# A change to a kernel

A Trainium2 kernel in raw Bass. Each change is traced through the code before it is run; then its result is given, and at the end why.

## The inputs

From the reference program:

~~~python
D_MODEL = 1024
BATCH = 1
SEQ = 256
DEPTH = 1
M_HEADS = 4
M_HEAD_DIM = D_MODEL // (2 * M_HEADS)
M_CHUNK = 64
CONV_W = 4
A_HEADS = 8
A_KV_GROUPS = 2
A_HPG = A_HEADS // A_KV_GROUPS
A_HEAD_DIM = D_MODEL // (2 * A_HEADS)
CMP_BLOCK = 32
CMP_STRIDE = 16
SEL_BLOCK = 64
SEL_TOP_N = 16
WINDOW = 512
Q_BLOCK = 128
FORCED_BONUS = 1e3
NUM_BUCKETS = 32
MAX_DISTANCE = 128
N_EXPERTS = 32
TOP_K = 4
D_EXPERT = D_MODEL
SWIGLU_LIMIT = 7.0
SWIGLU_ALPHA = 1.702
EXPERT_ROWS = 128
EPS = 1e-6
D_MIX = M_HEADS * M_HEAD_DIM + A_HEADS * A_HEAD_DIM
SPLIT_SIZES = (
    M_HEADS * M_HEAD_DIM,
    M_HEADS * M_HEAD_DIM,
    M_HEADS * M_HEAD_DIM,
    M_HEADS * M_HEAD_DIM,
    M_HEADS,
    M_HEADS,
    A_HEADS * A_HEAD_DIM,
    A_KV_GROUPS * A_HEAD_DIM,
    A_KV_GROUPS * A_HEAD_DIM,
    A_KV_GROUPS * A_HEAD_DIM,
    A_KV_GROUPS * A_HEAD_DIM,
    A_KV_GROUPS * A_HEAD_DIM,
    A_KV_GROUPS * A_HEAD_DIM,
    A_HEADS * 3,
)
D_IN = sum(SPLIT_SIZES)
DEPTH_2 = 2
def setup_inputs(seed=0):
    out = dict(first_inputs(seed))
    for name, value in second_inputs(seed + 1).items():
        if name != "x":
            out[name + "_2"] = value
    return out
def setup_inputs(seed=0):
    import zlib
    import numpy as np
    out = dict(_drawn_inputs(seed))
    spreads = {}
    factors = {'g_post_ffn': 3.16,
     'pos_cmp_k': 8.0,
     'b_router': 3.717,
     'b_up': 8.0,
     'b_down': 8.0,
     'q_norm_g_2': 8.0,
     'k_norm_g_2': 7.055,
     'lambda_q1_2': 3.279,
     'subln_g_2': 4.251,
     'b_rg_2': 8.0,
     'b_ig_2': 8.0,
     'rec_norm_g_2': 3.858,
     'norm_ffn_g_2': 3.72}
    for name, (base, spread) in spreads.items():
        noise = np.random.default_rng([zlib.crc32(name.encode()), seed]).standard_normal(out[name].shape)
        drawn = base * np.exp(spread * noise) if base else spread * noise
        out[name] = __import__('jax').numpy.asarray(drawn.astype(out[name].dtype))
    for name, factor in factors.items():
        out[name] = (out[name] * factor).astype(out[name].dtype)
    return out
~~~

## The kernel

This version passes the check below. Parts that the changes do not touch are left out, as marked.

~~~python
import math
from contextlib import ExitStack
import numpy as np
import concourse.bass as bass
from concourse import mybir
F32 = mybir.dt.float32
I32 = mybir.dt.int32
ALU = mybir.AluOpType
ACT = mybir.ActivationFunctionType
AX_X = mybir.AxisListType.X
P = 128
D = 1024
CHUNKS = D // P
S = 256
TT = S // P
# ... lines 16 to 19 left out
MH, MD = 4, 128
AH, AG, AD = 8, 2, 64
CMP_BLOCK, CMP_STRIDE = 32, 16
NCMP = (S - CMP_BLOCK) // CMP_STRIDE + 1
# ... lines 24 to 56 left out
    half = BUCKETS // 2
# ... lines 58 to 61 left out
def constants():
    at, width = const_at()
# ... lines 64 to 110 left out
def spread_last(ap, n):
    return ap.unsqueeze(len(ap.shape)).broadcast_to(list(ap.shape) + [n])
# ... lines 113 to 134 left out
SEMS = """consts_in params_in x_in bias_rows_in small_in slab_used
params_turned params_ready x_turned residual_ready trel_made trel_out trel_copied bias_read
cmp_bias_made cmp_bias_ready bias_turned bias_ready
# ... lines 138 to 144 stand in the diff
placed listed list_turned table_ready biases_in gates_turned gates_t steps_v steps_a ada_used cmp_w_in rows_copied c_in c_turned params2_in params2_turned lam_in lam_exp lam_read lam_made lru_log""".split()
PASS_SEMS = """sel_ready hot_ready pg_ready bias_used u_free sig_ready act_ready gathered x_rows
scattered x_copied x_turned pg_turned pg_rows act_turned act_t y_rows acc_done steps""".split()
AGAIN = {
# ... lines 149 to 154 left out
    "gates_made": ("h2_ready", 8), "gates_sig": ("scored", 8), "lru_exp": ("max_ready", 8), "mult_in": ("prob_ready", 8),
    "mult_out": ("prob_scaled", 8), "gelu_in": ("p_turned", 8), "gelu_sig": ("pt_ready", 8), "rec_sq": ("pv_made", 8),
    "rec_mean": ("conv_ready", 4), "rec_root": ("conv_sig", 4), "rec_ready": ("qk_ready", 4), "v_made": ("kcv_ready", 1),
# ... lines 158 to 164 stand in the diff
    "gu_out": ("x1_ready", 8), "down_made": ("y_var", 1), "down_added": ("n2_var", 1), "n_u": None, "f_u": None, "m_part": None, "g_scaled": None, "gate_w_in": None, "gains_in": None,
    "x_out": ("n2_sq", 8), "rows_out": ("n2_summed", 1), "stored": None, "steps2": None, "steps2_a": None,
}
def build(nc, x, c, w_ada, b_ada, g_pre_mix, g_post_mix, g_pre_ffn, g_post_ffn, w_in, b_gates, conv_qk,
# ... lines 169 to 174 left out
    r1, n1 = rows_at(ROWS1, 0)
    r2, n2 = rows_at(ROWS2, n1)
    pos_at = n1 + n2
    n_cols = pos_at + 64
    trel = nc.dram_tensor("bias_by_distance", (AH, 384), F32)
    with ExitStack() as ctx:
        def sb(name, shape, dt=F32, stack=ctx):
            return stack.enter_context(nc.sbuf_tensor(name, shape, dt))
# ... lines 183 to 186 left out
        pb = [ctx.enter_context(nc.psum_tensor(f"bank{i}", [P, 512], F32)) for i in range(8)]
        ring = sb("ring", [P, SLOTS, SLOT])
        cst = sb("cst", [P, cwidth])
        C = {n: cst[:, a:a + w] for n, (a, w) in cat.items()}
        PC = sb("param_cols", [P, n_cols])
        xT = sb("xT", [P, CHUNKS, T2])
        ones = sb("ones", [P, P])
# ... lines 194 to 197 left out
        yT = sb("yT", [P, CHUNKS, T2])
# ... lines 199 to 212 left out
        hv, sqv, yv = hT[:, :, 0:S], sq[:, :, 0:S], yT[:, :, 0:S]
        sc = sb("silu_c", [P, CHUNKS])
        one = ExitStack()
        b1 = lambda name, shape, dt=F32: sb(name, shape, dt, one)
        PR1 = b1("param_rows1", [n1, P])
        PR2 = b1("param_rows2", [n2, P])
# ... lines 219 to 231 left out
        PAIRS_L = CMP_STRIDE // 2
        WCK = in_spare(CMP_BLOCK * AD // 2).rearrange("p (m e) -> p m e", e=AD)
        WCV = in_spare(CMP_BLOCK * AD // 2).rearrange("p (m e) -> p m e", e=AD)
        ZC = in_spare(8 * (3 + S)).rearrange("p (k n) -> p k n", k=8)
        SG = in_spare(4 * S).rearrange("p (a k n) -> p a k n", a=2, k=2)
        KCV = in_spare(2 * S).rearrange("p (k n) -> p k n", k=2)
        KP = in_spare(4 * S).rearrange("p (k a g j m) -> p k a g j m", k=2, a=2, g=AG, m=PAIRS_L)
# ... lines 239 to 242 left out
        CR = b1("c_rows", [CHUNKS, P])
        share = b1("share", [P, 1])
        A1 = b1("A1", [P, CHUNKS])
# ... lines 246 to 252 stand in the diff
        QT = b1("q_nsa", [P, 4, S])
        KD = b1("k_nsa", [P, 4, S])
        VS = b1("v_nsa", [P, 2, TT, P])
        VM = b1("v_mlstm", [P, TT, 512])
        metain = VM[0:META, :, :].rearrange("p t n -> p (t n)")
        SO = b1("sig_o", [P, 4, S])
        KC = b1("k_cmp", [P, 2, NCMP])
# ... lines 260 to 277 stand in the diff
        two = ExitStack()
        b2 = lambda name, shape, dt=F32: sb(name, shape, dt, two)
        E1 = 32 * BLOCKS + 1
# ... lines 281 to 310 left out
        PAIRS = 2 * AH // 2
# ... lines 312 to 321 left out
        N_PARAM, N_PARAM2, N_SMALL = 6 + 4, 9, 3 + 2 + 4
        def sync_block1(sp):
            sp.dma_start(CR[:], c[0].rearrange("(r p) -> r p", p=P)).then_inc(s["c_in"], 16)
            at_ident = cat["ident"][0]
            sp.dma_start(cst[:, at_ident:at_ident + P], consts[:, at_ident:at_ident + P]).then_inc(s["c_in"], 16)
            sp.dma_start(xin[:], x[0].rearrange("(t p) d -> p t d", p=P)).then_inc(s["x_in"], 16)
            sp.dma_start(metain[:], meta_tokens_2).then_inc(s["x_in"], 16)
# ... lines 329 to 332 left out
            for name, src in rows.items():
                a = r1[name]
                sp.dma_start(PR1[a:a + ROWS1[name], :], src).then_inc(s["params_in"], 16)
            for a, src in ((0, pos_cmp_k), (CMP_BLOCK, pos_cmp_v)):
                for half in (0, AD):
                    sp.dma_start(POSR[a:a + CMP_BLOCK, half:half + AD], src[0]).then_inc(s["params_in"], 16)
            sp.dma_start(rbx[0:BUCKETS, :], rel_bias).then_inc(s["bias_rows_in"], 16)
            for n, (kind, j) in enumerate(EARLY):
                if n == 1:
                    sp.dma_start(cst[:, at_ident + P:cwidth], consts[:, at_ident + P:cwidth]).then_inc(s["consts_in"], 16)
                if n >= EARLY_SLOTS:
                    sp.wait_ge(*early_used(n - EARLY_SLOTS))
                sp.dma_start(slab(n % EARLY_SLOTS, CHUNKS, 256), slab_src(kind, j)).then_inc(slot_in[n % EARLY_SLOTS], 16)
        def scalar_loads(act):
# ... lines 347 to 349 left out
            flat = lambda v: v.rearrange("l (r p) -> (l r) p", p=P)
# ... lines 351 to 354 left out
            for name, src in rows.items():
                a = r2[name] - n1
                act.dma_start(PR2[a:a + ROWS2[name], :], src).then_inc(s["params2_in"], 16)
# ... lines 358 to 361 left out
        def gpsimd_block1(pool):
            pool.memset(rbx[BUCKETS:BUCKETS + 1, :], NEG).then_inc(s["const_ready"], 1)
            pool.wait_ge(s["const_ready"], 1)
            pool.memset(ones[:], 1.0).then_inc(s["const_ready"], 1)
            pool.memset(mean_d[:], 1.0 / D).then_inc(s["const_ready"], 1)
            pool.memset(ZC[:, :, 0:3], 0.0).then_inc(s["const_ready"], 1)
            pool.memset(eps[:], EPS).then_inc(s["const_ready"], 1)
            pool.memset(share[:], 1.0 / 32).then_inc(s["const_ready"], 1)
            pool.wait_ge(s["const_ready"], 6)
# ... lines 371 to 377 stand in the diff
            def root(summed, bank, done):
                act.wait_ge(s[summed], 1)
                act.activation(rstd[:, 0:S], bank[:, 0:S], ACT.Sqrt, bias=eps[:]).then_inc(s[done], 1)
# ... lines 381 to 392 left out
            act.activation(TR, pb[5][0:AH, 0:384], ACT.Copy).then_inc(s["trel_copied"], 1)
# ... lines 394 to 403 left out
            ins.then_inc(s["bias_ready"], 1)
# ... lines 405 to 408 left out
            act.wait_ge(s["small_in"], 16 * N_SMALL)
            z_wait(0)
            act.activation(GR[:, 0, :], pb[0][0:MH, 0:S], ACT.Identity, bias=BG[:, 0:1])
# ... lines 412 to 417 stand in the diff
                    act.wait_ge(s["qk_ready"], j - 1)
                act.activation(SG[:, j % 2, :, :], CV[:, 2 * j:2 * j + 2, :], ACT.Sigmoid).then_inc(s["conv_sig"], 1)
            for j in range(4):
# ... lines 421 to 423 left out
                act.activation(ZC[:, 2 * j:2 * j + 2, 3:3 + S], pair(2 + j), ACT.Copy).then_inc(s["z_out"], 1)
            z_wait(6)
            act.activation(KCV[:], pair(6), ACT.Copy).then_inc(s["z_out"], 1)
            conv_sigmoid(0)
            z_wait(7)
            act.activation(QT[:, 0:2, :], pair(7), ACT.Copy, scale=AD ** -0.5).then_inc(s["z_out"], 1)
            z_wait(8)
            act.activation(QT[:, 2:4, :], pair(8), ACT.Copy, scale=AD ** -0.5).then_inc(s["z_out"], 1)
            conv_sigmoid(1)
            for br in range(2):
                z_wait(9 + br)
# ... lines 435 to 438 left out
                act.activation(VS[:, br, :, :], bank[:, S:2 * S].rearrange("p (t n) -> p t n", t=2), ACT.Copy)\
                   .then_inc(s["z_out"], 1)
            conv_sigmoid(2)
            act.wait_ge(s["cmp_made"], 1)
            for half in range(2):
                act.activation(KC[AD * half:AD * half + AD, :, :], pb[5][0:AD, 0:AG * NCMP].rearrange("e (g j) -> e g j", g=AG), ACT.Copy)
# ... lines 445 to 470 stand in the diff
                    u, rows = 2 * p + side, prob_rows(p, side)
                    act.activation(rows[:, 0:P], rows[:, 0:P], ACT.Exp, bias=NM[:, u, 0:1], scale=-1.0, accum_out=SM[:, u, 0:1])
                    ins = act.activation(rows[:, P:384], rows[:, P:384], ACT.Exp, bias=NM[:, u, 1:2], scale=-1.0, accum_out=SM[:, u, 1:2])
                ins.then_inc(s["prob_ready"], 1)
            def pair_copy(p):
                act.wait_ge(s["p_turned"], p + 1)
                if p >= 2:
                    act.wait_ge(s["pv_made"], p - 1)
# ... lines 479 to 483 left out
            def heads_out(c):
                act.wait_ge(s["pv_made"], 2 * c + 2)
                act.activation(yv[:, 4 + c, :], pb[4 + c % 2][:, 0:S], ACT.Copy).then_inc(s["ya_ready"], 1)
# ... lines 487 to 492 left out
            act.wait_ge(s["ym_ready"], 4)
            act.wait_ge(s["pv_made"], PAIRS)
# ... lines 495 to 497 left out
            for j in range(4):
                act.wait_ge(s["y_made"], j + 1)
                act.activation(hv[:, 2 * j:2 * j + 2, :], pb[j][:].rearrange("p (k n) -> p k n", k=2), ACT.Copy).then_inc(s["y_out"], 1)
            root("y_summed", pb[7], "y_var")
            root("n2_summed", pb[5], "n2_var")
            for b in range(4):
                act.wait_ge(s["h2_turned"], b + 1)
                act.activation(h2[:, b // 2, 512 * (b % 2):512 * (b % 2) + 512], pb[b][:], ACT.Copy).then_inc(s["h2_rows"], 1)
            act.wait_ge(s["logit_exp_in"], 1)
            act.activation(RW[:, 4, :, :], RW[:, 3, :, :], ACT.Exp).then_inc(s["logit_exp"], 1)
            act.wait_ge(q1["gathered"], 1)
            act.activation(xrow[:], pb[3][:], ACT.Copy).then_inc(q1["x_copied"], 1)
# ... lines 510 to 513 left out
            act.activation(lam_sum[:, 1:2], lam_sum[:, 0:1], ACT.Exp).then_inc(s["lam_exp"], 1)
            st(act.activation(lru_c[:, 1, :], lru_c[:, 0, :], ACT.Exp))
            act.activation(lru_c[:, 2, :], lru_c[:, 1, :], ACT.Ln, bias=ones[:, 0:1]).then_inc(s["lru_log"], 1)
            act.wait_ge(s["gates_turned"], 1)
            act.activation(gtT[:], pb[5][0:E, 0:S], ACT.Copy).then_inc(s["gates_t"], 1)
        def vector_block1(dve):
            st = Steps(dve, s["steps_v"])
            tt, ts, stt = dve.tensor_tensor, dve.tensor_scalar, dve.scalar_tensor_tensor
            pc = lambda name, n: PC[:, r1[name]:r1[name] + n]
            def modulation_rows(p):
                if p < 4:
                    dve.wait_ge(s["ada_used"], 2 * p + 2)
                    dve.tensor_copy(MR[:, p % 2, :], pb[mod_bank(p)][:]).then_inc(s["rows_copied"], 1)
                    return
                if p >= 6:
                    dve.wait_ge(s["ada_cols"], p - 5)
                n = [EARLY_AT["ada", 2 * p + half] for half in range(2)]
                w = [slab(m % EARLY_SLOTS, CHUNKS, 256) for m in n]
                for m in n:
                    dve.wait_ge(slot_in[m % EARLY_SLOTS], 16 * (m // EARLY_SLOTS + 1))
                for k in range(CHUNKS):
                    for half in range(2):
                        acc = MR[:, p % 2, 256 * half:256 * half + 256]
                        if k:
                            ins = stt(acc, w[half][:, k, :], sc[:, k:k + 1], acc, ALU.mult, ALU.add)
                        else:
                            ins = ts(acc, w[half][:, k, :], sc[:, k:k + 1], None, ALU.mult)
                        if k == CHUNKS - 1:
                            ins.then_inc(s["ada_used"], 1)
                    if k < CHUNKS - 1:
                        st(ins)
# ... lines 545 to 549 left out
            dve.reciprocal(rstd[:, 0:S], rstd[:, 0:S]).then_inc(s["rstd_ready"], 1)
# ... lines 551 to 553 left out
            dve.tensor_copy(PC[:, pos_at:n_cols], pb[4][:, n1:n1 + 64]).then_inc(s["params_ready"], 1)
# ... lines 555 to 561 left out
            dve.wait_ge(s["params_ready"], 1)
# ... lines 563 to 566 left out
            for k in range(CHUNKS):
                ts(hv[:, k, :], sqv[:, k, :], A1[:, k:k + 1], mod[:, k:k + 1], ALU.mult, ALU.add).then_inc(s["h_ready"], 1)
            def conv(j):
                dve.wait_ge(s["z_out"], 3 + j)
# ... lines 571 to 580 left out
                ins.then_inc(s["conv_ready"], 1)
            def silu(j):
# ... lines 583 to 590 stand in the diff
            modulation_rows(5)
            dve.wait_ge(s["z_out"], 7)
# ... lines 593 to 603 left out
            modulation_rows(6)
            silu(1)
# ... lines 606 to 664 stand in the diff
            st(ts(CM[:, 0, :], CM[:, 0, :], -1.0e29, None, ALU.max))
            tt(CL[:], CL[:], spread_last(CM[:, 0, :], NCMP), ALU.subtract).then_inc(s["cmp_logit"], 1)
            dve.wait_ge(s["cmp_exp"], 1)
# ... lines 668 to 670 left out
            for par in range(2):
                gate = GA[:].rearrange("p q (hh par b) -> p par q hh b", par=2, b=3)[:, par, :, :, 0]
                ins = tt(CM[:, 3, 8 * par:8 * par + 8].rearrange("p (q hh) -> p q hh", q=2),
# ... lines 674 to 679 stand in the diff
                    dve.wait_ge(s["p_turned"], p - 2)
                for side, h in enumerate(heads_of(p)):
# ... lines 682 to 685 left out
            def pair_scale(p):
                br = p % 2
# ... lines 688 to 694 left out
                for side in range(2):
                    u, rows = 2 * p + side, prob_rows(p, side)
                    ts(rows[:, 0:P], rows[:, 0:P], SM[:, u, 0:1], None, ALU.mult)
# ... lines 698 to 703 stand in the diff
                if p + 2 < PAIRS:
                    pair_logits(p + 2)
            modulation_rows(10)
            modulation_rows(11)
            for j in range(4):
                dve.wait_ge(s["y_out"], j + 1)
                part = hv[:, 2 * j:2 * j + 2, :]
                tt(sqv[:, 2 * j:2 * j + 2, :], part, part, ALU.mult).then_inc(s["sq_y_ready"], 1)
# ... lines 712 to 715 left out
            stt(A2[:], mod[:, 32:40], 1.0, pc("g_pre_ffn", CHUNKS), ALU.add, ALU.mult).then_inc(s["mod_ready"], 1)
# ... lines 717 to 722 left out
            for k in range(CHUNKS):
                stt(xv[:, k, :], sqv[:, k, :], gt1[:, k:k + 1], xv[:, k, :], ALU.mult, ALU.add).then_inc(s["x1_ready"], 1)
# ... lines 725 to 730 left out
            for k in range(CHUNKS):
                ts(hv[:, k, :], sqv[:, k, :], A2[:, k:k + 1], mod[:, 24 + k:25 + k], ALU.mult, ALU.add).then_inc(s["h2_ready"], 1)
# ... lines 733 to 738 left out
            tt(RW[:, 3, :, :], LG[:], spread_last(V8[:, :, 0], E), ALU.subtract).then_inc(s["logit_exp_in"], 1)
# ... lines 740 to 810 left out
        def tensor_block1(pe):
            mm, tp = pe.matmul, pe.transpose
            ident = C["ident"]
# ... lines 814 to 870 left out
            pe.wait_ge(s["params_ready"], 1)
# ... lines 872 to 882 left out
            def unit(u):
                if u >= 4:
                    pe.wait_ge(s["z_out"], u - 3)
                return pb[u % 4]
            def columns(dst, w, first=False):
                for k in range(CHUNKS):
                    if first:
                        pe.wait_ge(s["h_ready"], k + 1)
# ... lines 891 to 896 left out
            pe.wait_ge(s["bias_ready"], 1)
            pe.wait_ge(s["small_in"], 16 * N_SMALL)
            columns(unit(0)[0:MH, 0:S], lambda k: wg[:, k, 0:4], first=True)
            columns(pb[0][0:MH, S:2 * S], lambda k: wg[:, k, 4:8]).then_inc(s["z_made"], 1)
# ... lines 901 to 903 left out
            def column_unit(u, j):
                w = arrive(EARLY_AT["w_in", j])
                bank = unit(u)
                for m in range(2):
                    ins = columns(bank[:, S * m:S * m + S], lambda k: w[:, k, P * m:P * m + P])
                ins.then_inc(s["z_made"], 1)
            def next_pair(j):
                if j in PAIR_AFTER:
# ... lines 912 to 920 stand in the diff
                columns(bank[:, 0:S], lambda k: w[:, k, 0:P])
                for t in range(TT):
# ... lines 923 to 1000 stand in the diff
                    for side, h in enumerate(heads_of(p)):
                        dst = score_bank(p, side)[:, 0:P] if q.start == 0 else score_bank(p, side)[:, P:384]
                        ins = mm(dst, QT[half(h), h // 2, q], KD[half(h), 2 * br + h // 4, keys], start=True, stop=True)
# ... lines 1004 to 1009 stand in the diff
                    for b in range(3):
                        ins = tp(pb[2 + side][:, P * b:P * b + P], prob_rows(p, side)[:, P * b:P * b + P], ident)
# ... lines 1012 to 1017 stand in the diff
                v = slice(AD * (c // 2), AD * (c // 2) + AD)
                out = [pb[4 + c % 2][half(h), :] for h in heads_of(p)]
# ... lines 1020 to 1022 left out
                for side in range(2):
                    ins = mm(out[side][:, P:S], VS[:, br, 1, v], pts[side][:, S:384], start=False, stop=False)
                if br:
# ... lines 1026 to 1034 stand in the diff
                    scores(p + 2)
                turn(p)
                if p >= 1:
# ... lines 1038 to 1080 left out
            mm(pb[7][:, 2 * E:3 * E], ones[:], m1, start=False, stop=True).then_inc(s["placed"], 1)
# ... lines 1082 to 1094 left out
        def sync_experts(sp):
            for j in FIRST:
                if j < EARLY_SLOTS:
                    sp.wait_ge(*early_used(max(n for n in range(N_EARLY) if n % EARLY_SLOTS == j)))
# ... lines 1099 to 1104 stand in the diff
            with sp.Fori(1, E) as e:
                before = sp.value_load(table[0:1, 2, bass.ds(e - 1, 1)], min_val=1, max_val=ITEMS)
                for j in range(EXPERT_SLABS):
                    sp.wait_ge(expert_used, EXPERT_SLABS * before + (j + 1))
                    dst, src = expert_slab(e, j)
                    sp.dma_start(dst, src).then_inc(slot_in[j], 16)
        def tensor_pass(pe, q):
            mm, tp, ident = pe.matmul, pe.transpose, C["ident"]
# ... lines 1113 to 1231 left out
        def vector_pass(dve, q, count):
            ts = dve.tensor_scalar
# ... lines 1234 to 1289 left out
        part = lambda i: flat_fa[:, 1100 + 4 * T2 * i:1100 + 4 * T2 * (i + 1)].rearrange("p (k n) -> p k n", k=4)
# ... lines 1291 to 1366 left out
        def tensor_block2(pe):
            mm, tp, ident = pe.matmul, pe.transpose, C["ident"]
# ... lines 1369 to 1382 left out
            for l in range(L2):
# ... lines 1384 to 1444 left out
                for k in range(CHUNKS):
                    for g, w in enumerate((*w_q, *w_k)):
                        ins = mm(pb[0][32 * g:32 * g + 32, 0:256], hT[:, k, S - META:T2], w[:, k, :], start=(k == 0), stop=(k == CHUNKS - 1),
                                 skip_group_check=True)
# ... lines 1449 to 1501 left out
                if l == 0:
                    for c, bank in enumerate((3, 6)):
                        r = slice(HD2 * c, HD2 * c + HD2)
                        for h in range(H2):
                            ins = mm(pb[bank][32 * h:32 * h + 32, 0:META], QT2[r, h, S - META:T2], KT2[r, h, S:T2], start=True, stop=True,
                                     skip_group_check=True)
# ... lines 1508 to 1516 left out
                for k in range(CHUNKS):
                    for g in range(2):
                        ins = mm(pb[6][32 * g:32 * g + META, 0:256], hT[:, k, S:T2], w_v[g][:, k, :], start=(k == 0), stop=(k == CHUNKS - 1),
                                 skip_group_check=True)
# ... lines 1521 to 1782 left out
        def vector_block2(dve):
            tt, ts, stt = dve.tensor_tensor, dve.tensor_scalar, dve.scalar_tensor_tensor
# ... lines 1785 to 1989 left out
        block = ctx.enter_context(nc.Block())
# ... lines 1991 to 2039 left out
~~~

## The check

Each version is built for the chip and then run in the instruction-level simulator with its race detector on. The run must end, and the outputs must be finite and agree with the reference within bounds. A version can fail by a data race, a semaphore race, a deadlock, NaN or inf, wrong values, a read of memory that it has not written, or a refusal by the build. The simulator fills memory that was never written with NaN and refuses most reads of bytes that still belong to an earlier tile. The race detector takes semaphore waits and drains, with what follows from them, as order. Queue order serves between TensorE's matmuls and transposes, except in the row-tile case below; on another engine it does not order a compute instruction's write after an earlier compute instruction's read, whatever the distance. It also counts as data races, when nothing orders them, two engines on one PSUM bank and 32-partition quadrant, reads included; two matmuls from different row tiles of one tiling mode into one bank and quadrant; and two Pool instructions in which different Q7 cores both read or both write the same 16 partitions, the cores being counted from each operand's start partition. A wait on an engine's compute instruction covers its earlier compute instructions. Most reads of SBUF or PSUM bytes last written under another tensor's name are refused, padding included.

## Change 1, to the kernel above

~~~diff
--- before.py
+++ after.py
@@ -138,7 +138,7 @@
 sq_ready norm_summed rstd_ready c_sig c_silu ada_made ada_cols params2_read ada_rest_made mod_ready h_ready h2_ready
 z_made z_out conv_ready conv_sig qk_ready kcv_ready cmp_made cmp_out const_ready
 gate_abs gate_log rows_ready a_turned a_ready rows_spread decay_in decay_ready decay_masked
-floor_ready qk_made w_ready num_made ym_ready
+floor_ready qk_made w_ready den_made num_made row_scaled head_turned ym_ready
 cmp_scored cmp_logit cmp_exp cmp_prob cmp_turned cmp_pt scored max_ready prob_ready prob_scaled
 p_turned pt_ready pv_made ya_ready y_made y_out sq_y_ready y_summed x1_ready
 var_ready y_var n2_var n2_sq n2_summed h2_turned h2_rows routed logits_ready logit_exp_in logit_exp gates_ready
@@ -158,7 +158,7 @@
     "v_out": ("cmp_made", 1), "scored2": ("cmp_out", 1), "max2": ("gate_abs", 1), "prob2": ("rows_ready", 1),
     "mixed2": ("a_turned", 1), "turned2": ("a_ready", 1), "at2": ("gate_log", 1), "o2_made": ("rows_spread", 4),
     "tail_scored": ("decay_in", 4), "tail_max": ("decay_ready", 4), "tail_prob": ("decay_masked", 4),
-    "tail_mixed": ("floor_ready", 4), "tail_turned": ("qk_made", 4), "tail_t": ("w_ready", 4), "o2_tail": ("num_made", 4),
+    "tail_mixed": ("floor_ready", 1), "tail_turned": ("qk_made", 4), "tail_t": ("w_ready", 4), "o2_tail": ("num_made", 4),
     "o2_root": ("ym_ready", 4), "o2_rows": ("cmp_scored", 1), "o2_turned": ("cmp_logit", 1), "att_ready": ("cmp_exp", 1),
     "out2_made": ("cmp_prob", 1), "out2_added": ("cmp_turned", 1), "f_sq": ("cmp_pt", 1), "f_summed": ("ya_ready", 4),
     "f_root": ("y_made", 4), "f_h": ("y_out", 4), "gu_made": ("sq_y_ready", 4), "g_sig": ("y_summed", 1),
@@ -246,7 +246,7 @@
         GR = b1("gate_rows", [MH, 2, S])
         GW = b1("gate_work", [MH, 6, S])
         MM = b1("max_rows", [MH, 2, S])
-        aC = b1("a_cols", [P, 2 * MH])
+        aC = b1("a_cols", [P, 4 * MH])
         GA = b1("branch_gates", [P, TT, 24])
         CV = b1("conv_out", [P, 8, S])
         GB = CV
@@ -260,18 +260,19 @@
         VC = b1("v_cmp", [NCMP, 2, AD])
         idle_h = hT[:].rearrange("p k n -> p (k n)")
         idle_s = sq[:].rearrange("p k n -> p (k n)")
-        two_of = lambda flat, a, n: flat[:, a:a + 2 * n].rearrange("p (b n) -> p b n", b=2)
         DE = b1("decay", [P, 2, 384])
-        WT = two_of(idle_h, 0, 384)
+        DE4 = idle_s[:, 0:4 * 384].rearrange("p (h n) -> p h n", h=MH)
         PT = idle_h[:, 0:4 * 384].rearrange("p (b n) -> p b n", b=4)
-        EN = two_of(idle_s, 0, S)
-        DD = two_of(idle_s, 512, S)
+        FL = idle_s[:, 1600:1600 + 2 * MH]
+        ND = idle_s[:, 1632:1632 + 2 * MH]
+        head_bank = lambda h: pb[(0, 5, 6, 7)[h]]
+        YR = lambda h: yT[:, 4 + h, 0:S]
         PR01 = idle_s[:, 0:4 * 384].rearrange("p (b n) -> p b n", b=4)
         prob_rows = lambda pair, side: DE[:, side, :] if pair % 3 == 2 else PR01[:, 2 * (pair % 3) + side, :]
         CL = idle_s[:, 1792:1792 + 16 * NCMP].rearrange("p (a i) -> p a i", a=16)
-        CM = idle_h[:, 1536:1600].rearrange("p (a i) -> p a i", a=4)
+        CM = idle_s[:, 1536:1600].rearrange("p (a i) -> p a i", a=4)
         TR = idle_h[0:AH, 0:384]
-        PTC = CV[0:NCMP, :, :]
+        PTC = ZC[:].rearrange("p k n -> p (k n)")[0:NCMP, 0:8 * S].rearrange("p (h n) -> p h n", h=AH)
         NM = b1("neg_max", [P, 16, 2])
         SM = b1("prob_sum", [P, 16, 2])
         one.close()
@@ -371,7 +372,7 @@
             pool.wait_ge(s["consts_in"], 16)
             for h in range(MH):
                 pool.wait_ge(s["decay_ready"], h + 1)
-                blocks = DE[:, h % 2, 0:384].rearrange("p (b j) -> p b j", b=3)[:, 0:3:2, :]
+                blocks = DE4[:, h, :].rearrange("p (b j) -> p b j", b=3)[:, 0:3:2, :]
                 pool.tensor_tensor(blocks, blocks, spread(C["causal"], 2), ALU.mult).then_inc(s["decay_masked"], 1)
         def scalar_block1(act):
             st = Steps(act, s["steps_a"])
@@ -412,6 +413,9 @@
             act.activation(GR[:, 1, :], pb[0][0:MH, S:2 * S], ACT.Identity, bias=BG[:, 1:2]).then_inc(s["z_out"], 1)
             z_wait(1)
             act.activation(GA[:], pb[1][:, 0:48].rearrange("p (t n) -> p t n", t=2), ACT.Sigmoid).then_inc(s["z_out"], 1)
+            act.wait_ge(s["gate_abs"], 1)
+            st(act.activation(GW[:, 1, :], GW[:, 0, :], ACT.Exp))
+            act.activation(GW[:, 2, :], GW[:, 1, :], ACT.Ln, bias=ones[0:MH, 0:1]).then_inc(s["gate_log"], 1)
             def conv_sigmoid(j):
                 act.wait_ge(s["conv_ready"], j + 1)
                 if j >= 2:
@@ -445,26 +449,30 @@
             for g in range(AG):
                 ins = act.activation(VC[:, g, :], pb[6][32 * g:32 * g + NCMP, 0:AD], ACT.Copy)
             ins.then_inc(s["cmp_out"], 1)
-            for j in range(2):
+            def decay_exp(h):
+                act.wait_ge(s["decay_in"], h + 1)
+                act.activation(DE4[:, h, :], DE4[:, h, :], ACT.Exp, scale=-1.0).then_inc(s["decay_ready"], 1)
+            def value_rows(j):
                 z_wait(11 + j)
                 act.activation(VM[:, :, 256 * j:256 * j + 256], pair(11 + j), ACT.Copy).then_inc(s["z_out"], 1)
+            act.wait_ge(s["a_ready"], 1)
+            act.activation(FL, aC[:, 2 * MH:4 * MH], ACT.Exp, scale=-1.0).then_inc(s["floor_ready"], 1)
+            decay_exp(0)
+            decay_exp(1)
+            value_rows(0)
+            decay_exp(2)
+            decay_exp(3)
+            act.wait_ge(s["cmp_logit"], 1)
+            act.activation(CL[:], CL[:], ACT.Exp).then_inc(s["cmp_exp"], 1)
+            value_rows(1)
             conv_sigmoid(3)
+            act.wait_ge(s["cmp_turned"], 1)
+            for g in range(4):
+                ins = act.activation(PTC[:, 2 * g:2 * g + 2, :], pb[7][32 * g:32 * g + NCMP, :].rearrange("p (h n) -> p h n", h=2), ACT.Copy)
+            ins.then_inc(s["cmp_pt"], 1)
             for j in range(2):
                 z_wait(13 + j)
                 act.activation(SO[:, 2 * j:2 * j + 2, :], pair(13 + j), ACT.Sigmoid).then_inc(s["z_out"], 1)
-            act.wait_ge(s["gate_abs"], 1)
-            st(act.activation(GW[:, 1, :], GW[:, 0, :], ACT.Exp))
-            act.activation(GW[:, 2, :], GW[:, 1, :], ACT.Ln, bias=ones[0:MH, 0:1]).then_inc(s["gate_log"], 1)
-            for h in range(MH):
-                act.wait_ge(s["decay_in"], h + 1)
-                act.activation(DE[:, h % 2, :], DE[:, h % 2, :], ACT.Exp, scale=-1.0).then_inc(s["decay_ready"], 1)
-                act.activation(EN[:, h % 2, :], pb[h][:, S:2 * S], ACT.Exp, scale=-1.0).then_inc(s["floor_ready"], 1)
-            act.wait_ge(s["cmp_logit"], 1)
-            act.activation(CL[:], CL[:], ACT.Exp).then_inc(s["cmp_exp"], 1)
-            act.wait_ge(s["cmp_turned"], 1)
-            for b in range(4):
-                ins = act.activation(PTC[:, 2 * b:2 * b + 2, :], pb[b][0:NCMP, :].rearrange("p (h n) -> p h n", h=2), ACT.Copy)
-            ins.then_inc(s["cmp_pt"], 1)
             def pair_exp(p):
                 act.wait_ge(s["max_ready"], p + 1)
                 for side in range(2):
@@ -583,8 +591,22 @@
                 dve.wait_ge(s["conv_sig"], j + 1)
                 dve.wait_ge(s["conv_ready"], j + 1)
                 tt(CV[:, 2 * j:2 * j + 2, :], CV[:, 2 * j:2 * j + 2, :], SG[:, j % 2, :, :], ALU.mult).then_inc(s["qk_ready"], 1)
+            f, ig = GR[:, 1, :], GR[:, 0, :]
+            dve.wait_ge(s["z_out"], 1)
+            stt(GW[:, 0, :], f, -1.0, f, ALU.mult, ALU.min).then_inc(s["gate_abs"], 1)
+            dve.wait_ge(s["gate_log"], 1)
+            st(stt(GW[:, 3, :], f, 0.0, GW[:, 2, :], ALU.min, ALU.subtract))
+            row1 = ones[0:MH, 0:1].broadcast_to([MH, S])
+            st(dve.tensor_tensor_scan(GW[:, 4, :], row1, GW[:, 3, :], 0.0, ALU.mult, ALU.add))
+            st(tt(GW[:, 5, :], ig, GW[:, 4, :], ALU.subtract))
+            st(dve.tensor_tensor_scan(MM[:, 0, :], row1, GW[:, 5, :], -3.0e38, ALU.mult, ALU.max))
+            tt(MM[:, 1, :], MM[:, 0, :], GW[:, 4, :], ALU.add).then_inc(s["rows_ready"], 1)
             conv(0)
             conv(1)
+            dve.wait_ge(s["a_turned"], 1)
+            dve.tensor_copy(aC[:], pb[6][:, 0:4 * MH]).then_inc(s["a_ready"], 1)
+            dve.wait_ge(s["params2_turned"], 1)
+            dve.tensor_copy(PC[:, n1:pos_at], pb[5][:, 0:n2]).then_inc(s["params2_read"], 1)
             modulation_rows(4)
             conv(2)
             conv(3)
@@ -606,59 +628,36 @@
             modulation_rows(7)
             silu(2)
             modulation_rows(8)
-            f, ig = GR[:, 1, :], GR[:, 0, :]
-            st(stt(GW[:, 0, :], f, -1.0, f, ALU.mult, ALU.min))
-            dve.sem_inc(s["gate_abs"], 1)
-            modulation_rows(9)
-            silu(3)
-            dve.wait_ge(s["gate_log"], 1)
-            st(stt(GW[:, 3, :], f, 0.0, GW[:, 2, :], ALU.min, ALU.subtract))
-            row1 = ones[0:MH, 0:1].broadcast_to([MH, S])
-            st(dve.tensor_tensor_scan(GW[:, 4, :], row1, GW[:, 3, :], 0.0, ALU.mult, ALU.add))
-            st(tt(GW[:, 5, :], ig, GW[:, 4, :], ALU.subtract))
-            st(dve.tensor_tensor_scan(MM[:, 0, :], row1, GW[:, 5, :], -3.0e38, ALU.mult, ALU.max))
-            tt(MM[:, 1, :], MM[:, 0, :], GW[:, 4, :], ALU.add).then_inc(s["rows_ready"], 1)
-            dve.wait_ge(s["a_turned"], 1)
-            dve.tensor_copy(aC[:], pb[6][:, 0:2 * MH]).then_inc(s["a_ready"], 1)
-            dve.wait_ge(s["a_ready"], 1)
-            dve.wait_ge(s["params2_turned"], 1)
-            dve.tensor_copy(PC[:, n1:pos_at], pb[5][:, 0:n2]).then_inc(s["params2_read"], 1)
             def decay(h):
-                dve.wait_ge(s["rows_spread"], h + 1)
-                if h >= 2:
-                    dve.wait_ge(s["w_ready"], h - 1)
-                ts(DE[:, h % 2, 0:S], pb[h][:, 0:S], aC[:, h:h + 1], 0.0, ALU.subtract, ALU.max)
-                ts(DE[:, h % 2, S:384], pb[h][:, P:S], aC[:, MH + h:MH + h + 1], 0.0, ALU.subtract, ALU.max)\
+                dve.wait_ge(s["rows_spread"], 2 * (h // 2) + 2)
+                if h == 0:
+                    dve.wait_ge(s["a_ready"], 1)
+                    dve.wait_ge(s["h_ready"], CHUNKS)
+                a = S * (h % 2)
+                ts(DE4[:, h, 0:S], pb[7][:, a:a + S], aC[:, h:h + 1], 0.0, ALU.subtract, ALU.max)
+                ts(DE4[:, h, S:384], pb[7][:, a + P:a + S], aC[:, MH + h:MH + h + 1], 0.0, ALU.subtract, ALU.max)\
                     .then_inc(s["decay_in"], 1)
             def weights(h):
                 dve.wait_ge(s["qk_made"], h + 1)
                 dve.wait_ge(s["decay_masked"], h + 1)
-                if h >= 2:
-                    dve.wait_ge(s["num_made"], h - 1)
-                stt(WT[:, h % 2, :], pb[4 + h % 2][:, 0:384], MD ** -0.5, DE[:, h % 2, :], ALU.mult, ALU.mult)\
-                    .then_inc(s["w_ready"], 1)
+                stt(DE4[:, h, :], head_bank(h)[:, 0:384], MD ** -0.5, DE4[:, h, :], ALU.mult, ALU.mult).then_inc(s["w_ready"], 1)
+            def scale_rows(h):
+                dve.wait_ge(s["num_made"], h + 1)
+                tt(YR(h).rearrange("p (t n) -> p t n", t=TT), head_bank(h)[:, 0:S].rearrange("p (t n) -> p t n", t=TT),
+                   spread_last(ND[:, h:2 * MH:MH], P), ALU.mult).then_inc(s["row_scaled"], 1)
             def head_out(h):
-                dve.wait_ge(s["num_made"], h + 1)
-                dve.wait_ge(s["floor_ready"], h + 1)
-                bank = pb[6 + h % 2]
-                dd = DD[:, h % 2, :]
-                st(stt(dd, bank[:, S:2 * S], -1.0, EN[:, h % 2, :], ALU.mult, ALU.max))
-                st(tt(dd, bank[:, S:2 * S], dd, ALU.max))
-                st(dve.reciprocal(dd, dd))
-                st(tt(dd, dd, SO[:, h, :], ALU.mult))
-                tt(yv[:, h, :], bank[:, 0:S], dd, ALU.mult).then_inc(s["ym_ready"], 1)
+                dve.wait_ge(s["head_turned"], h + 1)
+                dve.wait_ge(s["z_out"], 14 + h // 2)
+                bank = pb[(3, 5)[h // 2]]
+                tt(yv[:, h, :], bank[:, S * (h % 2):S * (h % 2) + S], SO[:, h, :], ALU.mult).then_inc(s["ym_ready"], 1)
             decay(0)
             decay(1)
-            weights(0)
-            for h in range(MH):
-                if h + 1 < MH:
-                    weights(h + 1)
-                head_out(h)
-                if h + 2 < MH:
-                    decay(h + 2)
+            modulation_rows(9)
+            decay(2)
+            decay(3)
             dve.wait_ge(s["cmp_scored"], 1)
             for par in range(2):
-                ins = tt(CL[:, 8 * par:8 * par + 8, :], pb[par][:, 0:120].rearrange("p (a i) -> p a i", i=NCMP),
+                ins = tt(CL[:, 8 * par:8 * par + 8, :], pb[5 + par][:, 0:120].rearrange("p (a i) -> p a i", i=NCMP),
                          CB[:, 120 * par:120 * par + 120].rearrange("p (a i) -> p a i", i=NCMP), ALU.add)
             st(ins)
             st(dve.tensor_reduce(CM[:, 0, :], CL[:], AX_X, ALU.max))
@@ -674,6 +673,16 @@
                          CM[:, 2, 8 * par:8 * par + 8].rearrange("p (q hh) -> p q hh", q=2), gate, ALU.mult)
             st(ins)
             tt(CL[:], CL[:], spread_last(CM[:, 3, :], NCMP), ALU.mult).then_inc(s["cmp_prob"], 1)
+            silu(3)
+            for h in range(MH):
+                weights(h)
+            dve.wait_ge(s["den_made"], 1)
+            dve.wait_ge(s["floor_ready"], 1)
+            st(stt(ND, pb[3][:, 0:2 * MH], -1.0, FL, ALU.mult, ALU.max))
+            st(tt(ND, pb[3][:, 0:2 * MH], ND, ALU.max))
+            st(dve.reciprocal(ND, ND))
+            for h in range(MH):
+                scale_rows(h)
             def pair_logits(p):
                 dve.wait_ge(s["scored"], p + 1)
                 if p >= 3:
@@ -698,6 +707,8 @@
                     ins = ts(rows[:, P:384], rows[:, P:384], SM[:, u, 1:2], None, ALU.mult)
                 ins.then_inc(s["prob_scaled"], 1)
             pair_logits(0)
+            for h in range(MH):
+                head_out(h)
             pair_logits(1)
             for p in range(PAIRS):
                 pair_scale(p)
@@ -912,9 +923,74 @@
                     p = 4 + PAIR_AFTER.index(j)
                     if p > 4:
                         modulation_columns(p - 1)
+            def turn_gate_rows():
+                pe.wait_ge(s["rows_ready"], 1)
+                pe.wait_ge(s["bias_ready"], 1)
+                for t in range(TT):
+                    tp(pb[6][:, MH * t:MH * t + MH], GW[:, 5, P * t:P * t + P], ident[0:MH, 0:MH])
+                    ins = tp(pb[6][:, 2 * MH + MH * t:2 * MH + MH * t + MH], MM[:, 1, P * t:P * t + P], ident[0:MH, 0:MH])
+                ins.then_inc(s["a_turned"], 1)
+                pe.wait_ge(s["params2_in"], 16 * N_PARAM2)
+                tp(pb[5][:, 0:n2], PR2[:], ident[0:n2, 0:n2]).then_inc(s["params2_turned"], 1)
+            def spread_rows(h):
+                if h:
+                    pe.wait_ge(s["decay_in"], h)
+                for m in (h, h + 1):
+                    mm(pb[7][:, S * (m % 2):S * (m % 2) + S], C["pick"][0:MH, P * m:P * m + P], MM[:, 0, :], start=True, stop=True)\
+                        .then_inc(s["rows_spread"], 1)
+            half = lambda h: slice(AD * (h % 2), AD * (h % 2) + AD)
+            def cmp_scores():
+                pe.wait_ge(s["cmp_out"], 1)
+                pe.wait_ge(s["z_out"], 9)
+                for h in range(AH):
+                    for t in range(TT):
+                        a = NCMP * (4 * t + h // 2)
+                        ins = mm(pb[5 + h % 2][:, a:a + NCMP], QT[half(h), h // 2, P * t:P * t + P], KC[half(h), h // 4, :], start=True, stop=True)
+                ins.then_inc(s["cmp_scored"], 1)
+            def turn_cmp():
+                pe.wait_ge(s["cmp_prob"], 1)
+                for side in range(2):
+                    for t in range(TT):
+                        for c in range(4):
+                            g, a = 32 * c, S * side + P * t
+                            ins = mm(pb[7][g:g + NCMP, a:a + P], CL[:, 8 * side + 4 * t + c, :], ident, start=True, stop=True,
+                                     skip_group_check=True)
+                ins.then_inc(s["cmp_turned"], 1)
+            def qk(h):
+                if h == 0:
+                    pe.wait_ge(s["z_out"], 13)
+                    pe.wait_ge(s["cmp_logit"], 1)
+                if h == 3:
+                    pe.wait_ge(s["cmp_pt"], 1)
+                bank = head_bank(h)
+                mm(bank[:, 0:S], CV[:, 4 + h, 0:P], CV[:, h, :], start=True, stop=True)
+                mm(bank[:, S:384], CV[:, 4 + h, P:S], CV[:, h, P:S], start=True, stop=True).then_inc(s["qk_made"], 1)
+            def rows_by_weights(h, out0, out1, value, width):
+                w = DE4[:, h, :]
+                mm(out0, w[:, 0:P], value(0), start=True, stop=True)
+                mm(out1, w[:, P:S], value(0), start=True, stop=False)
+                return mm(out1, w[:, S:384], value(1), start=False, stop=True)
+            def denominators():
+                pe.wait_ge(s["z_out"], 12)
+                pe.wait_ge(s["w_ready"], MH)
+                for h in range(MH):
+                    ins = rows_by_weights(h, pb[3][:, h:h + 1], pb[3][:, MH + h:MH + h + 1], lambda t: ones[:, 0:1], 1)
+                ins.then_inc(s["den_made"], 1)
+            def numerators(h):
+                pe.wait_ge(s["w_ready"], h + 1)
+                rows_by_weights(h, head_bank(h)[:, 0:P], head_bank(h)[:, P:S], lambda t: VM[:, t, P * h:P * h + P], P).then_inc(s["num_made"], 1)
+            def turn_head(h):
+                pe.wait_ge(s["row_scaled"], h + 1)
+                bank = pb[(3, 5)[h // 2]]
+                for t in range(TT):
+                    a = S * (h % 2) + P * t
+                    ins = tp(bank[:, a:a + P], YR(h)[:, P * t:P * t + P], ident)
+                ins.then_inc(s["head_turned"], 1)
             for j in range(7):
                 column_unit(2 + j, j)
                 next_pair(j)
+                if j == 0:
+                    turn_gate_rows()
             for br in range(2):
                 w = arrive(EARLY_AT["w_in", 7 + br])
                 bank = unit(9 + br)
@@ -923,78 +999,48 @@
                     ins = rows(bank[:, S + P * t:S + P * t + P], lambda k: w[:, k, P:2 * P], t)
                 ins.then_inc(s["z_made"], 1)
                 next_pair(7 + br)
+            spread_rows(0)
+            pe.wait_ge(s["a_ready"], 1)
+            pe.wait_ge(s["params2_read"], 1)
             pe.wait_ge(s["kcv_ready"], 1)
             pe.wait_ge(s["cmp_w_in"], 16 * 2)
-            for half in range(2):
+            for part in range(2):
                 for m in range(PAIRS_L):
-                    i = PAIRS_L * half + m
-                    block = KP[:, :, half, :, half:half + NCMP, m]
+                    i = PAIRS_L * part + m
+                    block = KP[:, :, part, :, part:part + NCMP, m]
                     mm(pb[5][0:AD, 0:AG * NCMP], WCK[:, i, :], block[:, 0, :, :], start=(i == 0), stop=(i == CMP_STRIDE - 1))
                     for g in range(AG):
                         ins = mm(pb[6][32 * g:32 * g + NCMP, 0:AD], block[:, 1, g, :], WCV[:, i, :], start=(i == 0), stop=(i == CMP_STRIDE - 1),
                                  skip_group_check=True)
             ins.then_inc(s["cmp_made"], 1)
-            for j in range(2):
+            def value_unit(j):
                 w = arrive(EARLY_AT["w_in", 9 + j])
                 bank = unit(11 + j)
                 for t in range(TT):
                     ins = rows(bank[:, S * t:S * t + S], lambda k: w[:, k, :], t)
                 ins.then_inc(s["z_made"], 1)
                 next_pair(9 + j)
-            for j in range(2):
-                column_unit(13 + j, 11 + j)
-                next_pair(11 + j)
-            pe.wait_ge(s["params2_in"], 16 * N_PARAM2)
-            pe.wait_ge(s["cmp_out"], 1)
-            tp(pb[5][:, 0:n2], PR2[:], ident[0:n2, 0:n2]).then_inc(s["params2_turned"], 1)
-            pe.wait_ge(s["rows_ready"], 1)
-            pe.wait_ge(s["params_ready"], 1)
-            for t in range(TT):
-                ins = tp(pb[6][:, MH * t:MH * t + MH], GW[:, 5, P * t:P * t + P], ident[0:MH, 0:MH])
-            ins.then_inc(s["a_turned"], 1)
-            pe.wait_ge(s["z_out"], 15)
+            value_unit(0)
+            spread_rows(2)
+            cmp_scores()
+            value_unit(1)
+            turn_cmp()
+            column_unit(13, 11)
+            next_pair(11)
+            pe.wait_ge(s["qk_ready"], 4)
             for h in range(MH):
-                mm(pb[h][:], C["pick"][0:MH, P * h:P * h + P], MM[:].rearrange("h a n -> h (a n)"), start=True, stop=True)\
-                    .then_inc(s["rows_spread"], 1)
-            pe.wait_ge(s["qk_ready"], 4)
-            pe.wait_ge(s["a_ready"], 1)
-            def qk(h):
-                if h >= 2:
-                    pe.wait_ge(s["w_ready"], h - 1)
-                bank = pb[4 + h % 2]
-                mm(bank[:, 0:S], CV[:, 4 + h, 0:P], CV[:, h, :], start=True, stop=True)
-                mm(bank[:, S:384], CV[:, 4 + h, P:S], CV[:, h, P:S], start=True, stop=True).then_inc(s["qk_made"], 1)
-            def numden(h):
-                pe.wait_ge(s["w_ready"], h + 1)
-                if h >= 2:
-                    pe.wait_ge(s["ym_ready"], h - 1)
-                bank, w = pb[6 + h % 2], WT[:, h % 2, :]
-                mm(bank[:, 0:S], VM[:, 0, P * h:P * h + P], w[:, 0:S], start=True, stop=False)
-                mm(bank[:, P:S], VM[:, 1, P * h:P * h + P], w[:, S:384], start=False, stop=True)
-                mm(bank[:, S:2 * S], ones[:], w[:, 0:S], start=True, stop=False)
-                mm(bank[:, S + P:2 * S], ones[:], w[:, S:384], start=False, stop=True).then_inc(s["num_made"], 1)
-            pe.wait_ge(s["cmp_out"], 1)
-            pe.wait_ge(s["params2_read"], 1)
-            qk(0)
+                qk(h)
+            column_unit(14, 12)
+            next_pair(12)
+            denominators()
             for h in range(MH):
-                if h + 1 < MH:
-                    qk(h + 1)
-                numden(h)
-            pe.wait_ge(s["floor_ready"], 4)
-            pe.wait_ge(s["decay_in"], 4)
-            half = lambda h: slice(AD * (h % 2), AD * (h % 2) + AD)
-            for h in range(AH):
-                for t in range(TT):
-                    a = NCMP * (4 * t + h // 2)
-                    ins = mm(pb[h % 2][:, a:a + NCMP], QT[half(h), h // 2, P * t:P * t + P], KC[half(h), h // 4, :], start=True, stop=True)
-            ins.then_inc(s["cmp_scored"], 1)
-            pe.wait_ge(s["cmp_prob"], 1)
-            for h in range(AH):
-                for t in range(TT):
-                    ins = tp(pb[h // 2][0:NCMP, S * (h % 2) + P * t:S * (h % 2) + P * t + P], CL[:, 8 * (h % 2) + 4 * t + h // 2, :], ident)
-            ins.then_inc(s["cmp_turned"], 1)
+                numerators(h)
             def scores(p):
                 br = p % 2
+                if p == 0:
+                    pe.wait_ge(s["row_scaled"], 1)
+                if p == 1:
+                    pe.wait_ge(s["row_scaled"], MH)
                 if p >= 2:
                     pe.wait_ge(s["max_ready"], p - 1)
                 for q, keys in ((slice(0, P), slice(0, P)), (slice(P, S), slice(0, S))):
@@ -1004,6 +1050,9 @@
                 ins.then_inc(s["scored"], 1)
             def turn(p):
                 pe.wait_ge(s["prob_scaled"], p + 1)
+                if p == 0:
+                    pe.wait_ge(s["z_out"], 15)
+                    pe.wait_ge(s["ym_ready"], 2)
                 if p >= 1:
                     pe.wait_ge(s["pt_ready"], p)
                 for side in range(2):
@@ -1012,6 +1061,8 @@
                 ins.then_inc(s["p_turned"], 1)
             def values(p):
                 br, c = p % 2, p // 2
+                if br == 0 and c == 1:
+                    pe.wait_ge(s["ym_ready"], MH)
                 if br == 0 and c >= 2:
                     pe.wait_ge(s["ya_ready"], c - 1)
                 pe.wait_ge(s["pt_ready"], p + 1)
@@ -1026,9 +1077,10 @@
                     for side, h in enumerate(heads_of(p)):
                         ins = mm(out[side][:, 0:S], VC[:, h // 4, :], PTC[:, h, :], start=False, stop=True)
                 ins.then_inc(s["pv_made"], 1)
-            pe.wait_ge(s["cmp_pt"], 1)
-            pe.wait_ge(s["ym_ready"], 4)
+            pe.wait_ge(s["z_out"], 14)
             scores(0)
+            for h in range(MH):
+                turn_head(h)
             scores(1)
             for p in range(PAIRS):
                 if p + 2 < PAIRS:
@@ -1099,6 +1151,7 @@
                 elif j == EARLY_SLOTS:
                     sp.wait_ge(s["qk_ready"], 4)
                     sp.wait_ge(s["cmp_out"], 1)
+                    sp.wait_ge(s["pv_made"], PAIRS)
                 dst, src = expert_slab(0, j)
                 sp.dma_start(dst, src).then_inc(slot_in[j], 16)
             sp.wait_ge(s["table_ready"], 1)
~~~

### Trace

1. The hunks in order.
 - Semaphores `den_made`, `row_scaled` and `head_turned` are added. `AGAIN` takes `floor_ready` at 1 instead of 4.
 - `aC` grows to 16 columns.
 - `DE4`, `FL`, `ND` and `CM` go into `idle_s`; `PTC` goes into `ZC`; `YR` is `yT` chunks 4..7; `head_bank` is banks 0, 5, 6, 7.
 - Pool masks `DE4`.
 - ScalarE: the gate Exp/Ln moves early, `FL` replaces `EN`, and decay, value, compression and sigmoid work is reordered.
 - VectorE: the gate scan moves before `conv(0)`; decay is done in pairs from bank 7; then come compressed scores, weights, `ND`, `scale_rows`, and `head_out` after `pair_logits(0)`.
 - TensorE: `turn_gate_rows`, `spread_rows`, `cmp_scores`, `turn_cmp`, `qk`, `denominators`, `numerators`, `turn_head`, and new waits in `scores`, `turn` and `values`.
 - SP: a `pv_made` wait comes before the spare slabs are loaded.

2. Semaphore bases. `floor_ready` is now incremented once, by the single `FL` activation, so base 1 agrees. `qk_made`, `w_ready`, `num_made`, `rows_spread`, `decay_in` and `decay_ready` still reach 4, and `gate_abs` and `a_ready` reach 1. The bases hold.

3. Overlays in `idle_s`. `DE4` is 0..1535, `CM` 1536..1599, `FL` 1600..1607, `ND` 1632..1639 and `CL` 1792..2031, all disjoint. Could `DE4` overwrite `sqv` while it is still read? `decay(0)` waits `h_ready` at `CHUNKS`, so no. `FL` is written by ScalarE after `a_ready`, which VectorE raises after its `h_ready` instructions. `PR01` shares 0..1535 with `DE4`, but `pair_logits(0)` follows four `scale_rows`, the last waiting `num_made` at 4, so TensorE has finished reading the weights.

4. `PTC` in `ZC` needs 2048 of 2072 columns. ScalarE writes it after `cmp_turned`, which follows `cmp_prob`, hence after every VectorE `conv`. Its last reader is `values`, and the expert load over that spare space now waits `pv_made` at `PAIRS`. Closed.

5. Gate chain. ScalarE reaches `gate_abs` after `z_out` 2. VectorE needs `z_out` 1, then `gate_log`. TensorE waits `rows_ready` only after unit 2, and nothing before `rows_ready` needs unit 3. Then `a_turned` and `params2_turned` are met before VectorE's copies, and `cmp_made`'s banks 5 and 6 wait `a_ready` and `params2_read`. No cycle appears in the printed lines. `modulation_columns` and `PAIR_AFTER` are left out, so the `ada_cols` waits cannot be run here.

6. Decay through bank 7. `spread_rows(0)` writes m = 0 at columns 0..255 and m = 1 at 256..511, giving `rows_spread` 2. Could VectorE read one half while TensorE writes the other? `decay(0)` waits `2 * (h // 2) + 2` = 2, so both halves are done. `spread_rows(2)` waits `decay_in` 2 before rewriting, and `decay(2)` waits 4. The bank never has both engines in it. `turn_cmp` writes bank 7 after `cmp_prob`, later than `decay(3)`.

7. Compressed branch. `cmp_scores` writes banks 5 and 6 after `cmp_out`, one row tile per bank because rows and bank both follow `h % 2`. `turn_cmp` fills the four quadrants of bank 7 from full 128-row operands, so there is one row tile. Head 2c+side sits in quadrant c, columns S·side, which matches `PTC[:, 2 * g:2 * g + 2, :]`. `qk(0)` waits `cmp_logit` and `z_out` 13, releasing banks 5, 6 and 0; `qk(3)` waits `cmp_pt`, releasing bank 7.

8. Weights and sums. `weights(h)` waits `qk_made` and `decay_masked`. `denominators` waits `w_ready` 4 and `z_out` 12 (unit 11, bank 3). For h = 0 it writes column 0, then column 4 in two matmuls. The start on column 4 clears the bank's written-bits, but column 0 is already complete and its data stays, as the Trainium skill's PSUM page says. `numerators(h)` reuses the bank that `weights(h)` has read. `FL` has columns t·4+h from `aC[:, 8:16]`, the same order as `ND`, and `ND[:, h:8:4]` picks both tiles. The values follow the old formula transposed.

9. `turn_head` and `head_out`. TensorE runs, with no wait on `head_out`:
 `pe.wait_ge(s["row_scaled"], h + 1)`, `bank = pb[(3, 5)[h // 2]]`, two transposes at `S * (h % 2) + P * t`, then `head_turned`.
 For h = 0 the target is bank 3, columns 0..255, `head_turned` 1. For h = 1 it is bank 3, columns 256..511, `head_turned` 2. For h = 2 and 3 it is bank 5, both halves.
 VectorE runs `dve.wait_ge(s["head_turned"], h + 1)` and `dve.wait_ge(s["z_out"], 14 + h // 2)`, then reads `bank[:, S * (h % 2):...]` into `yv`.

10. Can `head_out(0)` read bank 3 while `turn_head(1)` writes it? `head_out(0)` starts from `head_turned` 1, which TensorE raises before `turn_head(1)`. That step waits only `row_scaled` 2, and `row_scaled` is already 4 because all four `scale_rows` precede `pair_logits(0)` on VectorE. So TensorE needs no `ym_ready` before writing columns 256..511.

11. Does another edge order the pair? On VectorE's side the last waits before `head_out(0)` are `scored` 1, raised before any `turn_head`, `head_turned` 1 and `z_out` 14, a ScalarE count unrelated to `turn_head(1)`. On TensorE's side `ym_ready` 2 is first waited in `turn(0)`, after `turn_head(3)` and `scores(1)`. Nothing orders them. Both touch all 128 partitions of bank 3; disjoint columns do not help, since the Trainium skill's PSUM page makes the collision unit bank × quadrant, reads included. The same holds for `head_out(2)` and `turn_head(3)` in bank 5. Step 6's paired wait has no counterpart here.

12. Remaining places. `scores(0)` and `scores(1)` wait `row_scaled` 1 and 4, and the printed waits also cover `z_out` 14. `turn(0)` waits `ym_ready` 2 and `z_out` 15 for its banks 2 and 3; `values` at c = 1 waits `ym_ready` 4 for bank 5. `YR` chunks are read by `turn_head` before `pv_made` lets ScalarE overwrite them. `score_bank` is left out, so its banks are not checked.

13. Weighing. The unordered TensorE write and VectorE read in banks 3 and 5 lack any edge on every schedule, so the detector should report them regardless of timing. No printed line gives an earlier certain fault. The forecast is a data race, a PSUM bank conflict between `turn_head(1)` and `head_out(0)`.

Verdict before the run: it fails with a data race (chance of passing: 6 in 100).

### Result

The version failed with a data race.

~~~text
PsumBankConflict: PSUM bank conflict (core 0): DVE READ(bank3) and the earlier PE WRITE(bank3) both use PSUM bank 3, partitions 0-31, and nothing orders them: the earlier instruction is PE instruction #563 and engine DVE is only synchronized with PE instructions through #561.
Prior Instruction I-3566 :  PE Matmult out=[dt.float32@bank3_set+384:[[512, 128], [1, 128]]] in=[dt.float32@cst_set:[[2851, 128], [1, 128]], dt.float32@yT_set+1488:[[2176, 128], [1, 128]]] start_tensor_calc=True stop_tensor_calc=True is_transpose=True tile_size=(128, 128) tile_position=(0, 0)  update:S[head_turned]++1
Current Instruction I-1625 : DVE TensorTensor wait:S[z_out]>=14 out=[dt.float32@yT_set:[[2176, 128], [1, 256]]] in=[dt.float32@bank3_set:[[512, 128], [1, 256]], dt.float32@sig_o_set:[[1024, 128], [1, 256]]] op=AluOpType.mult  update:S[ym_ready]++1
~~~

## Trying a fix

Steps 10 and 11 found this. PE #563 is the last transpose of `turn_head(1)`, raising `head_turned` to 2; DVE's bank 3 read is `head_out(0)`, synchronized only through #561. `head_out` must await both halves; `head_out(2)` has the same slip in bank 5.

~~~diff
--- before.py
+++ after.py
@@ -647,5 +647,5 @@
                    spread_last(ND[:, h:2 * MH:MH], P), ALU.mult).then_inc(s["row_scaled"], 1)
             def head_out(h):
-                dve.wait_ge(s["head_turned"], h + 1)
+                dve.wait_ge(s["head_turned"], 2 * (h // 2) + 2)
                 dve.wait_ge(s["z_out"], 14 + h // 2)
                 bank = pb[(3, 5)[h // 2]]
~~~

The waits become 2, 2, 4, 4, so each bank is read only after its four transposes. No cycle arises: `turn_head` needs only `row_scaled`, already 4 before `head_out(0)`. Later writes to banks 3 and 5 wait for `ym_ready` 2 and 4. The remaining risk is a fault hidden behind this one, likely in the left-out `score_bank` or modulation lines, or in the end of the reordered chain. A pass is the likelier result. Chance of passing: 82 in 100.

The patched version passed the check.

The run confirms the wait on both heads' transposes and shows no second fault behind it; the patched version was not run on a chip. The patch cures the fault. It gives up the overlap of `head_out(0)` with `turn_head(1)`, and of `head_out(2)` with `turn_head(3)`. The other side could be mended instead: a `ym_ready` wait in `turn_head` for `h` 1 and 3. The bank 5 half was not tested alone.

## Why change 1 failed

The deciding rule, from the Trainium skill's PSUM page, is that two engines are kept apart by bank and quadrant, reads included, not by columns.

In the kernel before the change `head_out` read `pb[6 + h % 2]`: adjacent heads used different banks, and `numden` waited `ym_ready` before it reused one.

By that page a chip is harmed if the accesses overlap in time: `PSUM_COLLISION`, with colliding reads mostly wrong. On this kernel: not run.

The trace in hindsight. Steps 10 and 11 decided it, and they hold.

The patched version passed, which settles for the simulator the doubt in step 5 about the left-out `modulation_columns` waits and in step 12 about the left-out `score_bank`. Both rested on unseen lines. The second pair that step 11 named, `head_out(2)` against `turn_head(3)` in bank 5, is not in the message; the patched version orders it with the same line, since `head_out(2)` now waits 4.

To carry over. When a change packs two heads into one PSUM bank and signals per head, check that each read of one half is ordered against every write of the other half in the same quadrants. Either the read waits for that write, or the write waits for that read; a wait on the read's own columns alone is not enough.
